# A change to a kernel

A Trainium2 kernel in raw Bass. Each change is traced through the code before it is run; then its result is given, and at the end why.

## The inputs

From the reference program:

~~~python
D_MODEL = 1024
BATCH = 1
SEQ = 256
DEPTH = 2
HEAD_DIM = 64
ROPE_DIM = HEAD_DIM // 4
ROPE_THETA = 500000.0
NORM_EPS = 1e-6
Q_BLOCK = 128
SCALE = HEAD_DIM ** -0.5
NEG = -1e30
FORCE = 1e9
NSA_HEADS = 5
CMP_BLOCK = 32
CMP_STRIDE = 16
CMP_HIDDEN = 128
SLC_BLOCK = 64
SLC_TOPN = 16
WIN = 512
DSA_HEADS = 5
IDX_HEADS = 8
IDX_DIM = 32
IDX_ROPE_DIM = IDX_DIM // 4
DSA_TOPK_MAX = 256
DIL_PAIRS = ((128, 1), (512, 4), (2048, 16))
DIL_HEADS_PER_GROUP = 2
DIL_HEADS = len(DIL_PAIRS) * DIL_HEADS_PER_GROUP
DIL_KEYS = DIL_PAIRS[0][0] // DIL_PAIRS[0][1] + 1
D_MIX = (NSA_HEADS + DSA_HEADS + DIL_HEADS) * HEAD_DIM
D_FF = 2816
CONV_WIDTH = 3
IN_SPLITS = (
    NSA_HEADS * HEAD_DIM,
    HEAD_DIM, HEAD_DIM,
    HEAD_DIM, HEAD_DIM,
    HEAD_DIM, HEAD_DIM,
    3 * NSA_HEADS,
    DSA_HEADS * HEAD_DIM, HEAD_DIM, HEAD_DIM,
    IDX_HEADS * IDX_DIM, IDX_DIM, IDX_HEADS,
    DIL_HEADS * HEAD_DIM, DIL_HEADS * HEAD_DIM, DIL_HEADS * HEAD_DIM,
)
DEPTH_2 = 1
def setup_inputs(seed=0):
    out = dict(first_inputs(seed))
    for name, value in second_inputs(seed + 1).items():
        if name != "x":
            out[name + "_2"] = value
    return out
def setup_inputs(seed=0):
    import zlib
    import numpy as np
    out = dict(_drawn_inputs(seed))
    spreads = {}
    factors = {'cmp_pos': 4.847,
     'conv_b': 3.905,
     'lru_b_a_2': 64.0,
     'lru_b_x_2': 52.181,
     'hgrn_norm_2': 3.982,
     'lru_conv_b_2': 4.097}
    for name, (base, spread) in spreads.items():
        noise = np.random.default_rng([zlib.crc32(name.encode()), seed]).standard_normal(out[name].shape)
        drawn = base * np.exp(spread * noise) if base else spread * noise
        out[name] = jnp.asarray(drawn.astype(out[name].dtype))
    for name, factor in factors.items():
        out[name] = (out[name] * factor).astype(out[name].dtype)
    return out
~~~

## The kernel

This version passes the check below. Parts that the changes do not touch are left out, as marked.

~~~python
from contextlib import ExitStack
from itertools import zip_longest
import numpy as np
import concourse.bass as bass
from concourse import mybir
F32 = mybir.dt.float32
F32R = mybir.dt.float32r
BF16 = mybir.dt.bfloat16
ALU = mybir.AluOpType
ACT = mybir.ActivationFunctionType
AX = mybir.AxisListType
D = 1024
L = 256
# ... lines 14 to 16 left out
CH = 2048
RAW = 4
# ... lines 19 to 57 left out
def stream_plan():
# ... lines 59 to 73 left out
    for k in BRANCHES:
        for half in range(2):
            plan += [("t", 2, "gate", k, q, CH) for q in gates_of(k == BRANCHES[0], half)]
            if k != BRANCHES[0]:
                plan.append(("b", 2, "branch", k, half, CH // 2))
            elif not half:
                plan.append(("b", 2, "branch", k, 0, CH))
    plan += [("t", 2, "out", n, k, CH) for k in range(2) for n in range(2)]
    for j in range(16):
        plan.append(("f", 2, "up", j, 0, CH))
        if j:
            plan.append(("d", 2, "down", j - 1, 0, CH))
    plan.append(("d", 2, "down", 15, 0, CH))
    return plan
class Signal:
    def __init__(self, owner, sem):
        self.owner, self.sem, self.n, self.at = owner, sem, 0, {}
    def __call__(self, *key):
        self.n += 1
        self.at[key] = self.n
        self.owner.prev = (self.sem, self.n)
        return self.sem, 1
    def __getitem__(self, key):
        key = key if isinstance(key, tuple) else (key,)
        if self.owner.counting:
            return self.sem, self.at.get(key, 1)
        return self.sem, self.at[key]
class Queue:
# ... lines 102 to 105 left out
    def wait_ge(self, sem, value):
        if self.seen.get(sem.name, 0) < value:
            self.e.wait_ge(sem, value)
            self.seen[sem.name] = value
# ... lines 110 to 114 left out
def program(nc, wst, prm, msk, prm2, gains, lvl, xt, x, out):
    ctx = ExitStack()
    with ctx:
        def sb(name, shape, dt=F32):
            return ctx.enter_context(nc.sbuf_tensor(name, shape, dt))
        def sem(name):
            return ctx.enter_context(nc.semaphore(name))
        plan = stream_plan()
        tile_at = {entry[1:5]: m for m, entry in enumerate(plan)}
# ... lines 124 to 129 stand in the diff
        X = sb("X", [128, 2, D])
        XN = sb("XN", [128, 2, D])
        hb2 = sb("hb2", [128, 8, 2, L], F32R)
        hh, hl = hb2[:, :, 0, :], hb2[:, :, 1, :]
        gh = sb("gh", [128, 2, 2, L], F32R)
        gl = sb("gl", [128, 2, 2, L], F32R)
# ... lines 136 to 141 stand in the diff
        gb = sb("gb", [128, D])
        rl = sb("rl", [128, 2, 512])
        E = sb("E", [128, 4, 512])
# ... lines 145 to 220 left out
        pr, cv = M[:, 6:8, :], lf
        ua, uu = (E[:, i, :].rearrange("p (f q) -> p f q", f=2) for i in range(2))
        spread_r = rl[:, 1, 0:L]
# ... lines 224 to 229 stand in the diff
            return (mg[:, 0, :, :], mg[:, 1, :, :]) if b else (gh[:, 0, :, :], gl[:, 0, :, :])
        def mixed_at(b):
            if b < 2:
                return gh[:, b, :, :], gl[:, b, :, :]
            return hh[:, 2 * b:2 * b + 2, :], hl[:, 2 * b:2 * b + 2, :]
# ... lines 235 to 238 left out
        def branch_summed(n, half, t):
# ... lines 240 to 242 left out
            return (used if t else half_used), (m,)
# ... lines 244 to 247 left out
        def signals(owner, names):
            return [Signal(owner, sem(n)) for n in names.split()]
        (warm_mm, half_used, used, turned, mm_qk, mm_idx, mm_cmp, mm_kv, mm_cs, mm_score, mm_pt, mm_val, mm_last, mm_ce,
         mm_small, mm_level, spread) = pe_all = signals(
            TQ, "warm_mm half_used used turned mm_qk mm_idx mm_cmp mm_kv mm_cs mm_score mm_pt mm_val mm_last mm_ce "
                "mm_small mm_level spread")
        (hi, squares, diag, hh_done, proj0, qk_a, gate_exp, relu, tanh_h, exped, pt_a, last_v, ce_turned, mix_hh, act,
         ff_low, ff_cc, ff_tanh, gh_done, gated, normed_a) = act_all = signals(
            SQ, "hi squares diag hh_done proj0 qk_a gate_exp relu tanh_h exped pt_a last_v ce_turned mix_hh act "
                "ff_low ff_cc ff_tanh gh_done gated normed_a")
        (lo_v, x_new, mean_sq, hl_done, proj1, roped, qk_v, zeroed, pos_done, scored, cmp_v, maxed, normed, selected,
         mix_hl, pt_v, dve, ff_sum, ff_conv, ff_glu, gl_done, level_w, picked, b_used, divisor) = dve_all = signals(
            VQ, "lo_v x_new mean_sq hl_done proj1 roped qk_v zeroed pos_done scored cmp_v maxed normed selected "
                "mix_hl pt_v dve ff_sum ff_conv ff_glu gl_done level_w picked b_used divisor")
        lo_g, powed, zero_g, roped_g, ones_set, pool = pool_all = signals(GQ, "lo_g powed zero_g roped_g ones_set pool")
        every = [*pe_all, *act_all, *dve_all, *pool_all]
        s_raw = [sem(f"s_raw{i}") for i in range(RAW)]
# ... lines 265 to 270 stand in the diff
        order = [m for m in range(NT) if not is_raw(m)]
        nth = {m: n for n, m in enumerate(order)}
        def landed(m):
            return s_raw[m % RAW], 16 * (m // RAW + 1)
        def on_pool(m):
            _, l, name, j, _, _ = plan[m]
            if l < 2:
                if l == 0 and name == "in" and j == 4:
                    return plan[m][4] == 1
                return name == "out" and (j or plan[m][4]) or name == "in" and j in (2, 3, 5)
            if name == "gate":
                n = BRANCHES.index(j)
                return n == 1 or (plan[m][4] > 0 if n == 0 else (n, plan[m][4]) in ((2, 2), (3, 0), (3, 2)))
            return name == "branch" or name == "out" and j == 0 or name == "tok" and plan[m][4] == 1
        def low_shared(m):
            return plan[m][1] < 2 and plan[m][2:5] == ("out", 0, 0) or plan[m][1:5] == (2, "in", 4, 0)
        def in_halves(m):
            return plan[m][1] == 0 and plan[m][2:5] == ("in", 2, 1)
        def lo_of(m):
            return lo_g if on_pool(m) else lo_v
        def lows(m):
            return (lo_g[m], lo_v[m]) if low_shared(m) else (lo_of(m)[m],)
        def is_last(m):
            return plan[m][1] < 2 and plan[m][2] == "in" and plan[m][3] == 5
        def stacked(m):
            return whi[:, split_slot(m), 0:1024].rearrange("p (k i c) -> p k i c", k=8, i=2)
        def split_slot(m):
            return nth[m] % SPL
# ... lines 299 to 304 left out
        def parts(m):
            return whi[:, split_slot(m), :], wlo[:, split_slot(m), :]
# ... lines 307 to 309 left out
        def tiles_before(m):
            return m + AHEAD + RAW
        R, SW, KB, KD, CT = 0, 9, 11, 12, 18
        IQ, IK, KCV, U = 15, 17, 18, 6
        def full(slot, c, scale=1.0):
            return (c, 128, scale, [(slot, 0, 0, 128)])
# ... lines 316 to 405 left out
        def tensor_program(e):
# ... lines 407 to 411 left out
            def weights_ready(m):
                q.wait_ge(*hi[m])
                for low in lows(m):
                    q.wait_ge(*low)
# ... lines 416 to 439 left out
            def tokens_half(m, t, bank, k0, first, last, ready, high_first=None, between=None,
                            source=lambda k: (hh[:, k, :], hl[:, k, :]), ks=(0, 1, 2, 3)):
                wh, wl = (w.rearrange("p (k c) -> p k c", k=4) for w in parts(m))
# ... lines 443 to 446 left out
                for k in ks:
                    high, low = source(k0 + k)
# ... lines 449 to 461 left out
                if ks[-1] == 3:
                    mm.then_inc(*(used(m) if t else half_used(m)))
            def very_first(m, banks, ready):
                wh, wl = (w.rearrange("p (k c) -> p k c", k=4) for w in parts(m))
                for pair in range(2):
                    for t in range(2):
                        s, o = slice(128 * t, 128 * t + 128), PB[banks[t]][:, :]
                        bank_free(banks[t])
                        for k in (2 * pair, 2 * pair + 1):
                            q.wait_ge(*(hi[m] if k == 3 else hi["quarter", k]))
# ... lines 472 to 474 left out
                for t in range(2):
# ... lines 476 to 479 left out
                    mm.then_inc(*(used(m) if t else half_used(m)))
            def weights_high_first(m, banks, k0, pieces, ready):
                wh, wl = (w.rearrange("p (k c) -> p k c", k=4) for w in parts(m))
# ... lines 483 to 489 left out
                q.wait_ge(*lo_of(m)[m])
                for t in range(2):
# ... lines 492 to 494 left out
                    mm.then_inc(*(used(m) if t else half_used(m)))
# ... lines 496 to 498 left out
            def features(m, bank, j, k0, k1, ready):
                wh, wl = (w.rearrange("p (k c) -> p k c", k=8) for w in parts(m))
# ... lines 501 to 510 left out
                if k1 == 8:
                    mm.then_inc(*(used(m) if j else half_used(m)))
            def features_high_first(m, bank, ready, high):
                wh, wl = (w.rearrange("p (k c) -> p k c", k=8) for w in parts(m))
# ... lines 515 to 517 left out
                for k in range(8):
                    q.wait_ge(*high[k // 2])
                    e.matmul(o, wh[:, k, 0:128], hh[:, k, :], start=k == 0, stop=False)
                    e.matmul(o, wl[:, k, 0:128], hh[:, k, :], start=False, stop=False)
# ... lines 522 to 528 left out
            def wide_features(m, bank, j, k0, k1, ready):
                wh, wl = (w.rearrange("p (k c) -> p k c", k=8) for w in parts(m))
# ... lines 531 to 536 left out
                for k in range(k0, min(k1, 7)):
                    q.wait_ge(*ready[k])
                    e.matmul(both, wh[:, k, s], hb2[:, k, :, :].rearrange("p i q -> p (i q)"), start=k == 0, stop=False)
                    e.matmul(high, wl[:, k, s], hh[:, k, :], start=False, stop=False)
                if k1 == 8:
                    q.wait_ge(*ready[7])
                    e.matmul(high, wl[:, 7, s], hh[:, 7, :], start=False, stop=False)
                    mm = e.matmul(both, wh[:, 7, s], hb2[:, 7, :, :].rearrange("p i q -> p (i q)"), start=False, stop=True)
                    mm.then_inc(*(used(m) if j else half_used(m)))
            def wide_by_k(m, banks, ready, high):
                behind = 2
                wh, wl = (w.rearrange("p (k c) -> p k c", k=8) for w in parts(m))
                blocks = [(slice(j * 128, j * 128 + 128), PB[banks[j]]) for j in range(2)]
                weights_ready(m)
                for i in range(8 + behind):
                    if i < 8:
                        q.wait_ge(*high[i])
                        for s, b in blocks:
                            e.matmul(b[:, 0:L], wl[:, i, s], hh[:, i, :], start=False, stop=False)
                    k = i - behind
                    if k >= 0:
                        q.wait_ge(*ready[k])
                        for j, (s, b) in enumerate(blocks):
                            mm = e.matmul(b[:, :], wh[:, k, s], hb2[:, k, :, :].rearrange("p i q -> p (i q)"), start=False,
                                          stop=k == 7)
                            if k == 7:
# ... lines 563 to 568 stand in the diff
                    bank_free(bank)
                    for k in range(7):
# ... lines 571 to 580 stand in the diff
            def down(m, j, last):
                wh, wl = (w.rearrange("p (k c) -> p k c", k=2) for w in parts(m))
                weights_ready(m)
                q.wait_ge(*gl_done[m])
# ... lines 585 to 587 left out
                for t in range(2):
                    s = slice(128 * t, 128 * t + 128)
                    for k in range(2):
                        ah, al = gh[:, j % 2, k, s], gl[:, j % 2, k, s]
                        for n in range(2):
# ... lines 593 to 595 left out
                            e.matmul(o, ah, wl[:, k, c], start=False, stop=False)
                            mm = e.matmul(o, al, wh[:, k, c], start=False, stop=last and k == 1)
                    mm.then_inc(*(used(m) if t else half_used(m)))
            def down_quarter(l, t, n):
                j = LAST_DOWN[l]
                m = tile_at[l, "down", j, 0]
                wh, wl = (w.rearrange("p (k c) -> p k c", k=2) for w in parts(m))
# ... lines 603 to 605 left out
                for k in range(2):
                    e.matmul(o, gh[:, j % 2, k, s], wh[:, k, c], start=False, stop=False)
                    e.matmul(o, gh[:, j % 2, k, s], wl[:, k, c], start=False, stop=False)
                    mm = e.matmul(o, gl[:, j % 2, k, s], wh[:, k, c], start=False, stop=k == 1)
                mm.then_inc(*(used(m) if t and n else half_used(m, t, n)))
# ... lines 611 to 698 left out
                a0, u0 = tile_at[l, "up", 0, 0], tile_at[l, "up", 11, 0]
# ... lines 700 to 711 left out
                        wide(tile_at[l, "up", j, 0], (0, 1), n2)
                        wide(tile_at[l, "up", 11 + j, 0], (2, 3), n2)
# ... lines 714 to 940 left out
            def second_block():
# ... lines 942 to 1010 left out
                def scan_turned():
                    q.wait_ge(*dve["scan gated"])
# ... lines 1013 to 1054 left out
                def branch(n, half):
                    m = branch_tile(n, half)
                    c = 0 if n else 1024 * half
                    wh, wl = (w[:, c:c + 1024].rearrange("p (k c) -> p k c", k=2) for w in parts(m))
# ... lines 1059 to 1070 left out
                def merged_turned(half):
                    for t in range(2):
                        q.wait_ge(*b_used[3, half, t, "sum"])
# ... lines 1074 to 1094 left out
                merged = [b_used["merged", k // 2] for k in range(8)]
# ... lines 1096 to 1101 left out
                for (t, n), b in DOWNB.items():
                    free[b] = b_used["post1", t, n]
# ... lines 1104 to 1109 left out
                for j in range(16):
                    b = 2 * (j % 2)
                    if j:
                        wide(tile_at[2, "up", j, 0], (b, b + 1), lp)
                    else:
                        wide_by_k(tile_at[2, "up", 0, 0], (0, 1), lp, [hh_done[("lp", 2), "column", k] for k in range(8)])
# ... lines 1116 to 1124 left out
        def scalar_program(e):
            q = SQ
            def split(m):
                if m is None:
# ... lines 1129 to 1131 left out
                if slot_before(m) is not None:
                    q.wait_ge(*used[slot_before(m)])
                if is_last(m):
                    e.activation(stacked(m)[:, :, 0, :], raw[:, m % RAW, 0:w].rearrange("p (k c) -> p k c", k=8),
                                 ACT.Copy).then_inc(*hi(m))
                elif in_halves(m):
                    for c, done in ((0, hi("half", m)), (CH // 2, hi(m))):
# ... lines 1139 to 1145 stand in the diff
                q.wait_ge(*stream_ready(n, t, h))
                e.activation(squared(n, t, h), X[:, t, 512 * h:512 * h + 512], ACT.Square, scale=1.0 / 32,
                             accum_out=norm_of[n][:, 2 * t + h:2 * t + h + 1]).then_inc(*squares(n, t, h))
            def square_half(n, h):
                for t in range(2):
                    square(n, t, h)
            def high_half(n, h, gain):
                q.wait_ge(s_prm, 16)
                for b in (2 * h, 2 * h + 1):
                    q.wait_ge(*turned[n, b])
                    for i in range(2):
                        k = 2 * b + i
                        a = e.activation(hh[:, k, :], PB[TURNB[n[0]][h][b % 2]][:, i * L:i * L + L], ACT.Copy,
                                         scale=gain[:, k:k + 1])
                        if n[0] == "lp":
                            a.then_inc(*hh_done(n, "column", k))
                    if n[0] != "lp":
                        a.then_inc(*hh_done(n, b))
            def diagonal(n):
                q.wait_ge(s_ident, 16)
                for t in range(2):
                    q.wait_ge(*powed[n, t])
                    e.activation(PT[:, 0, 128 * t:128 * t + 128], ident, ACT.Copy,
                                 scale=norm_of[n][:, 6 + t:7 + t]).then_inc(*diag(n, t))
            def layer(l):
                def project(b, t, bank):
                    c0, w = BLOCKS[b]
                    q.wait_ge(*(used if t else half_used)[tile_at[l, "in", b, 1]])
                    q.wait_ge(*powed[("n1", l), t])
                    e.activation(P[:, t, c0:c0 + w], PB[bank][:, 0:w], ACT.Copy,
                                 scale=norm_of["n1", l][:, 6 + t:7 + t]).then_inc(*proj0(l, b, t))
                def transposed(n):
                    b = PAIRB[n]
                    q.wait_ge(*mm_qk[l, n])
                    for i, (c, w, scale, copies) in enumerate(turn_pairs[n]):
                        for slot, r0, r1, rows in copies:
                            a = e.activation(QT[r1:r1 + rows, slot, :], PB[b][r0:r0 + rows, i * L:i * L + L], ACT.Copy,
                                             scale=scale)
                    a.then_inc(*qk_a(l, n))
                def indexer(t):
                    n = 128 * (t + 1)
                    q.wait_ge(*mm_idx[l, t])
                    for h in range(4):
                        if h >= 2:
                            q.wait_ge(*scored[l, t, h - 2])
                        elif t == 0:
                            q.wait_ge(*scored[l, 1, h + 2])
                        e.activation(rl[:, h % 2, 0:2 * n], PB[4 + h][:, 0:2 * n], ACT.Relu,
                                     scale=0.0625).then_inc(*relu(l, t, h))
                def high_laid(b):
# ... lines 1196 to 1199 left out
                    a.then_inc(*hh_done(("n1", 0), b))
                def split_quarter(k):
                    s = slice(512 * k, 512 * k + 512)
                    q.wait_ge(*(landed(0) if k >= 2 else (s_half[0], 16)))
                    e.activation(whi[:, 0, s], raw[:, 0, s], ACT.Copy).then_inc(*(hi(0) if k == 3 else hi("quarter", k)))
                def split_halves(m):
                    for c in range(0, CH, 1024):
                        q.wait_ge(*(landed(m) if c or m > 1 else (s_half[m], 16)))
                        e.activation(whi[:, m, c:c + 1024], raw[:, m, c:c + 1024],
                                     ACT.Copy).then_inc(*(hi(m) if c else hi("half", m)))
# ... lines 1210 to 1236 left out
                e.activation(gs, P[:, :, C_G:C_G + 15], ACT.Exp, scale=-1.0).then_inc(*gate_exp(l))
# ... lines 1238 to 1259 left out
                if l == 0:
                    e.activation(lam6[0], par("lam"), ACT.Abs).then_inc(*act())
                    q.wait_ge(*q.prev)
                    e.activation(lam6[1], lam6[0], ACT.Exp, scale=-1.0).then_inc(*act("lam"))
                for j in range(11):
                    ahead(l, "up", j, 0)
                    for i in range(2):
                        q.wait_ge(*(used if i else half_used)[tile_at[l, "up", j, 0]])
                        if j:
                            q.wait_ge(*ff_conv[l, j - 1])
                        e.activation(ua[:, i, :], PB[i][:, L:2 * L], ACT.Copy).then_inc(*ff_low(l, j, i))
# ... lines 1271 to 1274 left out
                    for i in range(2):
                        f = 2 * j + i
                        e.activation(cc[:, i, :], ua[:, i, :], ACT.Identity, scale=cw[:, 3 * f + 2:3 * f + 3],
                                     bias=cbp[:, f:f + 1]).then_inc(*ff_cc(l, j, i))
                    if j:
                        q.wait_ge(*ff_glu[l, j - 1])
                    for i in range(2):
                        q.wait_ge(*(used if i else half_used)[tile_at[l, "up", 11 + j, 0]])
                        e.activation(uu[:, i, :], PB[2 + i][:, L:2 * L], ACT.Copy).then_inc(*ff_low(l, j, 2 + i))
# ... lines 1284 to 1286 left out
                    e.activation(th[:, :, :], cc[:, :, :], ACT.Tanh, scale=0.5).then_inc(*ff_tanh(l, j))
                    q.wait_ge(*ff_glu[l, j])
                    if j >= 2:
                        q.wait_ge(*used[tile_at[l, "down", j - 2, 0]])
                    e.activation(gh[:, j % 2, :, :], th[:, :, :], ACT.Copy).then_inc(*gh_done(tile_at[l, "down", j, 0]))
                ahead(l, "down", 9, 0)
            def attention(l, transposed, project):
# ... lines 1294 to 1309 left out
                def divided(p):
                    for j in halves_of(p):
# ... lines 1312 to 1318 left out
                        a.then_inc(*normed_a(l, j))
                def turned(p):
                    for j in halves_of(p):
# ... lines 1322 to 1327 left out
                        e.activation(turned_at(j)[:, 0:n], PB[2 + j % 2][:, 0:n], ACT.Copy).then_inc(*pt_a(l, j))
# ... lines 1329 to 1334 left out
                def shared():
                    for j, c, g in third(1):
# ... lines 1337 to 1339 left out
                        if g:
                            a.then_inc(*normed_a(l, j))
                def mixed(b):
                    q.wait_ge(*mm_val[l, 5 if b < 2 else LAST])
                    e.activation(mixed_at(b)[0], PB[4 + b][:, :].rearrange("p (k q) -> p k q", k=2),
                                 ACT.Copy).then_inc(*mix_hh(l, b))
                ahead(l, "in", 2, 0)
                q.wait_ge(*cmp_v[l, "gelu in"])
                e.activation(h3, h2, ACT.Tanh, scale=float(2 * np.sqrt(2.0 / np.pi))).then_inc(*tanh_h(l))
# ... lines 1349 to 1402 left out
            def keep_y(n, src):
                if n >= 2:
                    q.wait_ge(*used[branch_tile(n - 2, 1)])
                e.activation(gh[:, n % 2, :, :], src, ACT.Copy).then_inc(*gh_done("y", n))
            def second_block():
# ... lines 1408 to 1416 left out
                for b in range(4):
                    q.wait_ge(*dve["scaled", b])
                    q.wait_ge(*used[tile_at[2, "tok", 0, b // 2]])
                    e.activation(hh[:, 2 * b:2 * b + 2, :], scaled[:, 2 * b:2 * b + 2, :], ACT.Copy).then_inc(*hh_done("in", b))
                ahead(2, "in", 4, 0)
                for t in range(2):
                    q.wait_ge(*used[tile_at[2, "tok", 0, 1]])
                    e.activation(vt[:, t, :], PB[4 + t][:, 0:256], ACT.Copy, scale=norm_of[n][:, 6 + t:7 + t])
                    q.wait_ge(*dve["half scales"])
                    e.activation(g1[:, t, :], PB[4 + t][:, 256:512], ACT.Tanh,
                                 scale=norm_of[n][:, t:t + 1]).then_inc(*act("tokens", t))
                def scan_branch():
                    ab, l1 = dd
                    q.wait_ge(*used[tile_at[2, "in", 4, 0]])
                    e.activation(ab, halves(6), ACT.Abs).then_inc(*act())
                    q.wait_ge(*q.prev)
                    e.activation(l1, ab, ACT.Exp, scale=-1.0).then_inc(*act())
# ... lines 1434 to 1438 left out
                    q.wait_ge(*used[tile_at[2, "in", 3, 0]])
                    e.activation(qs, halves(7), ACT.Copy).then_inc(*act("q"))
                    q.wait_ge(*act["f"])
                    e.activation(ks, l1, ACT.Identity, scale=-1.0, bias=1.0).then_inc(*act("keys"))
# ... lines 1443 to 1446 left out
                    e.activation(PT[:, :, :], Z[0].rearrange("p h f q -> p h (f q)"), ACT.Copy).then_inc(*act("cleared"))
# ... lines 1448 to 1466 left out
                    for i in range(len(LEVELS)):
# ... lines 1468 to 1471 left out
                        else:
                            last_queries()
                            q.wait_ge(*dve["lru square"])
                            e.activation(xc, xc, ACT.Sqrt, scale=-1.0).then_inc(*act("lru root"))
# ... lines 1476 to 1479 left out
                    for f in range(2):
                        q.wait_ge(*mm_small["between", f])
                        e.activation(sc[:, f, :], PB[4 + f][:, 0:256], ACT.Copy).then_inc(*act("between", f))
                    yield
                    for t in range(2):
                        q.wait_ge(*mm_small["scan", t])
                        q.wait_ge(*b_used[1, 1, 1, "sum"])
# ... lines 1487 to 1499 left out
                q.wait_ge(*used[tile_at[2, "in", 0, 0]])
                for f in range(2):
                    a = e.activation(xc[:, f, :], PB[0][:, 256 * f:256 * f + 256], ACT.Identity,
                                     scale=lcw[:, 4 * f + 3:4 * f + 4], bias=lcb[:, f:f + 1])
                a.then_inc(*act("xc"))
                ahead(2, "in", 1, 0)
                q.wait_ge(*used[tile_at[2, "in", 1, 0]])
# ... lines 1507 to 1510 left out
                e.activation(th[:, :, :], th[:, :, :], ACT.Tanh, scale=float(np.sqrt(2.0 / np.pi))).then_inc(*act("gelu"))
                q.wait_ge(*used[tile_at[2, "in", 2, 0]])
                e.activation(xp, halves(2), ACT.Copy).then_inc(*act("pool in"))
# ... lines 1514 to 1526 left out
                q.wait_ge(*used[tile_at[2, "in", 8, 0]])
                e.activation(pr, halves(0), ACT.Copy).then_inc(*act("conv in"))
# ... lines 1529 to 1539 left out
                def merged_high(half):
                    for b in (2 * half, 2 * half + 1):
                        q.wait_ge(*mm_small["merged", b])
                        e.activation(merged_at(b)[0], halves(MERGEB[half][b % 2]), ACT.Copy,
                                     scale=0.5).then_inc(*hh_done("merged", b))
                going = True
                for n, k in enumerate(BRANCHES):
                    for half in range(2):
                        for qq in gates_of(n == 0, half):
                            if n:
                                ahead(2, "gate", k, qq)
                            elif qq:
# ... lines 1552 to 1555 left out
                            if n == 0 and qq == 0:
                                q.wait_ge(*mm_small["pool"])
                                q.wait_ge(*dve["pool diff"])
                                for f in range(2):
                                    a = e.activation(s4[:, f, :], PB[6][:, 256 * f:256 * f + 256], ACT.Copy,
                                                     scale=psc[:, f:f + 1])
# ... lines 1562 to 1566 left out
                            for t in range(2) if qq % 2 else ():
                                q.wait_ge(*(used if t else half_used)[tile_at[2, "gate", k, qq]])
                                if n >= 2:
                                    q.wait_ge(*(b_used[0, qq // 2, t] if n == 2 else b_used[1, qq // 2, t, "sum"]))
                                e.activation(GT[:, n % 2, t, 512 * (qq // 2):512 * (qq // 2) + 512],
                                             PB[gate_bank(n, qq // 2, t)][:, :], ACT.Tanh,
                                             scale=0.5).then_inc(*gated(n, qq // 2, t))
# ... lines 1574 to 1584 left out
                summed_by = lambda t, n: (used if t else half_used)[tile_at[2, "out", n, 1]]
# ... lines 1586 to 1591 left out
                high_half(n, 0, par2("lp"))
                high_half(n, 1, par2("lp"))
                for j in range(16):
                    ahead(2, "up", j, 0)
# ... lines 1596 to 1601 stand in the diff
                        q.wait_ge(*used[tile_at[2, "down", j - 2, 0]])
                    e.activation(gh[:, j % 2, :, :], z, ACT.Copy).then_inc(*gh_done(tile_at[2, "down", j, 0]))
                    if j:
                        ahead(2, "down", j - 1, 0)
# ... lines 1606 to 1610 left out
            e.activation(nscr[1], half, ACT.Copy).then_inc(*act("first"))
            layer(0)
            layer(1)
            second_block()
# ... lines 1615 to 1621 stand in the diff
                if slot_before(m) is not None:
                    q.wait_ge(*used[slot_before(m)])
                s = slice(CH // 2 if low_shared(m) else 0, w)
                e.tensor_tensor(wlo[:, split_slot(m), s], raw[:, m % RAW, s], whi[:, split_slot(m), s].bitcast(F32),
# ... lines 1626 to 1637 left out
            def low_part(n, b, gain):
                q.wait_ge(*(hh_done[n, "column", 2 * b + 1] if n[0] == "lp" else hh_done[n, b]))
                for i in range(2):
                    k = 2 * b + i
                    e.scalar_tensor_tensor(hl[:, k, :], PB[TURNB[n[0]][b // 2][b % 2]][:, i * L:i * L + L], gain[:, k:k + 1],
                                           hh[:, k, :].bitcast(F32), ALU.mult, ALU.subtract).then_inc(*hl_done(n, k))
# ... lines 1644 to 1646 left out
            def summed(l, j, i, dst):
                if l < 2:
                    q.wait_ge(*ff_low[l, j, i])
                    e.tensor_tensor(dst, PB[i][:, 0:L], dst, ALU.add).then_inc(*ff_sum(l, j, i))
                    return
                q.wait_ge(*(used if i else half_used)[tile_at[l, "up", j, 0]])
                e.tensor_reduce(dst, PB[2 * (j % 2) + i][:, :].rearrange("p (h q) -> p q h", h=2), AX.X,
                                ALU.add).then_inc(*ff_sum(l, j, i))
            def add_out(l, t, n):
                m, xs = tile_at[l, "out", n, 1], X[:, t, 512 * n:512 * n + 512]
                q.wait_ge(*(used if t else half_used)[m])
# ... lines 1658 to 1692 left out
            def layer(l):
                def project(b, bank):
                    c0, w = BLOCKS[b]
                    q.wait_ge(*used[tile_at[l, "in", b, 1]])
# ... lines 1697 to 1745 left out
                def low_laid(b):
                    q.wait_ge(*hh_done[n1, b])
                    for k in (2 * b, 2 * b + 1):
                        e.scalar_tensor_tensor(hl[:, k, :], scaled[:, k, :], par("n10")[:, k:k + 1],
                                               hh[:, k, :].bitcast(F32), ALU.mult, ALU.subtract).then_inc(*hl_done(n1, k))
                def split_quarter(k):
                    s = slice(512 * k, 512 * k + 512)
                    q.wait_ge(*(hi[0] if k == 3 else hi["quarter", k]))
                    e.tensor_tensor(wlo[:, 0, s], raw[:, 0, s], whi[:, 0, s].bitcast(F32),
                                    ALU.subtract).then_inc(*(lo_v(0) if k == 3 else lo_v("quarter", k)))
                def split_halves(m):
                    for c in range(0, CH, 1024):
                        s = slice(c, c + 1024)
                        q.wait_ge(*(hi[m] if c else hi["half", m]))
# ... lines 1760 to 1992 left out
            def attention(l):
# ... lines 1994 to 2053 left out
                def mixed(b):
                    high, low = mixed_at(b)
# ... lines 2056 to 2082 left out
            def second_block():
# ... lines 2084 to 2139 left out
                def scan_branch():
# ... lines 2141 to 2240 left out
                    e.tensor_tensor(yo, yo, g1, ALU.mult).then_inc(*dve("scan gated"))
# ... lines 2242 to 2314 left out
                q.wait_ge(*used[tile_at[2, "in", 9, 0]])
# ... lines 2316 to 2327 left out
                def merged_low(half):
                    for b in (2 * half, 2 * half + 1):
                        high, low = merged_at(b)
                        q.wait_ge(*hh_done["merged", b])
                        e.scalar_tensor_tensor(low, halves(MERGEB[half][b % 2]), 0.5, high.bitcast(F32), ALU.mult,
                                               ALU.subtract).then_inc(*b_used("merged", b))
                going = True
                for n, k in enumerate(BRANCHES):
                    for half in range(2):
# ... lines 2337 to 2354 left out
                        for t in range(2):
# ... lines 2356 to 2358 left out
                            q.wait_ge(*gated[n, half, t])
                            gt, ms = GT[:, n % 2, t, c], MT[:, t, c]
                            e.scalar_tensor_tensor(gt if n else ms, gt, 1.0, PB[branch_bank(n, half, t)][:, :], ALU.add,
                                                   ALU.mult).then_inc(*b_used(n, half, t))
                            if not (n or half or t):
                                next(deep)
                            if n:
                                q.wait_ge(*q.prev)
                                e.tensor_tensor(ms, ms, gt, ALU.add).then_inc(*b_used(n, half, t, "sum"))
# ... lines 2368 to 2385 left out
                for j in range(16):
                    ahead(2, "up", j, 0)
# ... lines 2388 to 2392 left out
                                                       ALU.mult, ALU.mult)
                        v.then_inc(*dve("lp"))
                    z = (cc, th)[j % 2][:, :, :]
                    m = tile_at[2, "down", j, 0]
# ... lines 2397 to 2403 stand in the diff
                        ahead(2, "down", j - 1, 0)
                ahead(2, "down", 15, 0)
                for t in range(2):
                    post_gain("post2", t, 0, 48)
# ... lines 2408 to 2421 left out
        def pool_program(e):
            q = GQ
            def split(m):
                if not on_pool(m) and not low_shared(m):
                    return
                w = CH // 2 if low_shared(m) else plan[m][5]
                q.wait_ge(*(hi["half", m] if in_halves(m) else hi[m]))
                if slot_before(m) is not None:
                    q.wait_ge(*used[slot_before(m)])
                for c in range(0, w, PIECE):
                    s = slice(c, c + PIECE)
                    if c == CH // 2 and in_halves(m):
                        q.wait_ge(*hi[m])
                    if is_last(m):
                        k = slice(c // 64, (c + PIECE) // 64)
                        g = e.tensor_tensor(stacked(m)[:, k, 1, :], raw[:, m % RAW, s].rearrange("p (k c) -> p k c", c=64),
                                            stacked(m)[:, k, 0, :].bitcast(F32), ALU.subtract)
                        continue
                    g = e.tensor_tensor(wlo[:, split_slot(m), s], raw[:, m % RAW, s], whi[:, split_slot(m), s].bitcast(F32),
# ... lines 2441 to 2470 left out
            q.wait_ge(*ff_glu[1, 6])
# ... lines 2472 to 2485 left out
            e.tensor_tensor(r8, ss8, half, ALU.pow).then_inc(*powed("scan"))
            m = ahead_to(m, 2, "out", 1, 1)
            q.wait_ge(*mm_small["scan", 1])
# ... lines 2489 to 2494 stand in the diff
            def load_xt(h):
                e.dma_start(XN[:, h, :].rearrange("p (i c) -> p i c", i=2),
                            xt[2 * h:2 * h + 2].rearrange("i p c -> p i c")).then_inc(s_xt[h], 16)
            def load_halves(m):
                quarters = wst[m].rearrange("(i a) (b c) -> i (a b) c", i=4, b=4)
                for h, landing in enumerate((s_half[m], s_raw[m])):
                    e.dma_start(raw[:, m, 1024 * h:1024 * h + 1024].rearrange("p (i c) -> p i c", i=2),
                                quarters[2 * h:2 * h + 2].rearrange("i p c -> p i c")).then_inc(landing, 16)
            def load(m):
                w = plan[m][5]
# ... lines 2505 to 2510 stand in the diff
                            q.wait_ge(*low)
                e.dma_start(raw[:, m % RAW, 0:w], wst[m, :, 0:w]).then_inc(s_raw[m % RAW], 16)
            e.dma_start(prmt[:, FIRST[0]:FIRST[1]], prm[:, FIRST[0]:FIRST[1]]).then_inc(s_first, 16)
# ... lines 2514 to 2522 left out
            second = tile_at[1, "up", 2, 0]
            outer = tiles_before(tile_at[2, "out", 0, 0])
            ffn = tiles_before(tile_at[2, "up", 0, 0])
            for m in range(RAW, NT):
                if m == RAW:
                    e.dma_start(mskt[:, :, :], msk).then_inc(s_msk, 16)
                if m == tile_at[0, "up", 0, 0]:
# ... lines 2530 to 2534 left out
                if m == outer:
                    q.wait_ge(*b_used["merged", 3])
# ... lines 2537 to 2704 left out
~~~

## The check

Each version is built for the chip and then run in the instruction-level simulator with its race detector on. The run must end, and the outputs must be finite and agree with the reference within bounds. A version can fail by a data race, a semaphore race, a deadlock, NaN or inf, wrong values, a read of memory that it has not written, or a refusal by the build. The simulator fills memory that was never written with NaN and refuses most reads of bytes that still belong to an earlier tile.

## Change 1, to the kernel above

~~~diff
--- before.py
+++ after.py
@@ -124,6 +124,7 @@
         NT = len(plan)
         at, NPRM = param_layout()
         at2, NPRM2 = second_layout()
+        raw_at = -(-nc.sbuf_base // 32) * 32
         raw = sb("raw", [128, RAW, CH])
         whi = sb("whi", [128, SPL, CH], F32R)
         wlo = sb("wlo", [128, SPL, CH], F32R)
@@ -136,6 +137,7 @@
         mg = sb("mg", [128, 2, 2, L], F32R)
         prmt = sb("prmt", [128, NPRM])
         mskt = sb("mskt", [128, 9, 128], BF16)
+        pq_at = nc.sbuf_base
         PQ = sb("PQ", [128, 2 * PCOLS + ROOM])
         P = PQ[:, 0:2 * PCOLS].rearrange("p (t c) -> p t c", t=2)
         QT = PQ[:, 2 * PCOLS:2 * PCOLS + 21 * L].rearrange("p (j q) -> p j q", q=L)
@@ -224,6 +226,10 @@
         scaled = XN[:, :, :].rearrange("p t (k q) -> p (t k) q", q=L)
         gain_sq = XN[:, 0, :]
         ones = PT[:, 1, 0:128]
+        negative = nc.alloc_sbuf_tensor_at("negative", [128, 8 * L], F32R, offset=pq_at + 224)[:, :]
+        negative = negative.rearrange("p (k q) -> p k q", k=8)
+        low_in = [nc.alloc_sbuf_tensor_at(f"low{i}", [128, CH], F32R, offset=raw_at + 4 * CH * i)[:, :] for i in range(RAW)]
+        by_dma = [tile_at[2, "up", j, 0] for j in range(2, 16)]
         def merged_at(b):
             if b >= 2:
                 return hh[:, 2 * b:2 * b + 2, :], hl[:, 2 * b:2 * b + 2, :]
@@ -265,6 +271,10 @@
         s_xt = [sem("s_xt0"), sem("s_xt1")]
         s_x, s_ident = sem("s_x"), sem("s_ident")
         s_prm, s_msk, s_out, s_prm2, s_lvl, s_gb = (sem(n) for n in ("s_prm", "s_msk", "s_out", "s_prm2", "s_lvl", "s_gb"))
+        s_low = [sem(f"s_low{i}") for i in range(2)]
+        def low_landed(m):
+            j = by_dma.index(m)
+            return s_low[j % 2], 16 * (j // 2 + 1)
         s_first, s_half = sem("s_first"), [sem("s_half0"), sem("s_half1")]
         def is_raw(m):
             return plan[m][0] == "raw"
@@ -563,6 +573,9 @@
                                 mm.then_inc(*(used(m) if j else half_used(m)))
             def wide(m, banks, ready):
                 wh, wl = (w.rearrange("p (k c) -> p k c", k=8) for w in parts(m))
+                moving = hh
+                if m in by_dma:
+                    wl, moving = low_in[m % RAW].rearrange("p (k c) -> p k c", k=8), negative
                 blocks = [(slice(j * 128, j * 128 + 128), PB[banks[j]]) for j in range(2)]
                 q.wait_ge(*hi[m])
                 for (s, b), bank in zip(blocks, banks):
@@ -571,10 +584,14 @@
                         q.wait_ge(*ready[k])
                         e.matmul(b[:, :], wh[:, k, s], hb2[:, k, :, :].rearrange("p i q -> p (i q)"), start=k == 0, stop=False)
                 q.wait_ge(*ready[7])
-                q.wait_ge(*lo_of(m)[m])
+                if m in by_dma:
+                    q.wait_ge(*low_landed(m))
+                    q.wait_ge(*act["negative"])
+                else:
+                    q.wait_ge(*lo_of(m)[m])
                 for s, b in blocks:
                     for k in range(8):
-                        e.matmul(b[:, 0:L], wl[:, k, s], hh[:, k, :], start=False, stop=False)
+                        e.matmul(b[:, 0:L], wl[:, k, s], moving[:, k, :], start=False, stop=False)
                 for j, (s, b) in enumerate(blocks):
                     mm = e.matmul(b[:, :], wh[:, 7, s], hb2[:, 7, :, :].rearrange("p i q -> p (i q)"), start=False, stop=True)
                     mm.then_inc(*(used(m) if j else half_used(m)))
@@ -1139,7 +1156,8 @@
                         s = slice(c, c + CH // 2)
                         e.activation(whi[:, split_slot(m), s], raw[:, m % RAW, s], ACT.Copy).then_inc(*done)
                 else:
-                    e.activation(whi[:, split_slot(m), 0:w], raw[:, m % RAW, 0:w], ACT.Copy).then_inc(*hi(m))
+                    e.activation(whi[:, split_slot(m), 0:w], raw[:, m % RAW, 0:w], ACT.Copy,
+                                 scale=-1.0 if m in by_dma else 1.0).then_inc(*hi(m))
             def ahead(*tile):
                 split(two_on(*tile))
             def square(n, t, h):
@@ -1596,6 +1614,9 @@
                     if j == 0:
                         square_half(n, 0)
                         square_half(n, 1)
+                        q.wait_ge(*b_used[3, 1, 1, "sum"])
+                        q.wait_ge(*hh_done[n, "column", 7])
+                        e.activation(negative, hh, ACT.Copy, scale=-1.0).then_inc(*act("negative"))
                     z = (cc, th)[j % 2][:, :, :]
                     q.wait_ge(*ff_glu[2, j])
                     if j >= 2:
@@ -1615,7 +1636,7 @@
         def vector_program(e):
             q = VQ
             def split(m):
-                if m is None or on_pool(m):
+                if m is None or on_pool(m) or m in by_dma:
                     return
                 w = plan[m][5]
                 q.wait_ge(*hi[m])
@@ -2397,7 +2418,7 @@
                     for i in range(2):
                         summed(2, j, i, z[:, i, :])
                     q.wait_ge(*q.prev)
-                    e.scalar_tensor_tensor(z, z, 0.0, z, ALU.max, ALU.mult).then_inc(*ff_glu(2, j))
+                    e.scalar_tensor_tensor(z, z, 0.0, z, ALU.min if j > 1 else ALU.max, ALU.mult).then_inc(*ff_glu(2, j))
                     q.wait_ge(*gh_done[m])
                     e.tensor_tensor(gl[:, j % 2, :, :], z, gh[:, j % 2, :, :].bitcast(F32), ALU.subtract).then_inc(*gl_done(m))
                     if j:
@@ -2489,6 +2510,9 @@
             e.memset(PT[:, 1, :], 0.0).then_inc(*zero_g("sums"))
             root("post1")
             m = ahead_to(m, 2, "down", 15, 0)
+            for m in by_dma:
+                q.wait_ge(*hi[m])
+                e.dma_start(low_in[m % RAW], whi[:, split_slot(m), :].bitcast(F32), accum_op=ALU.add).then_inc(low_landed(m)[0], 16)
             root("post2")
         def sync_program(e):
             q = DQ
@@ -2505,6 +2529,8 @@
                 if m >= RAW:
                     if is_raw(m - RAW):
                         q.wait_ge(*mm_cmp[m - RAW])
+                    elif m - RAW in by_dma:
+                        q.wait_ge(*used[m - RAW])
                     else:
                         q.wait_ge(*hi[m - RAW])
                         for low in lows(m - RAW):
~~~

### Trace

1. The hunks, in order.
 - `raw_at` and `pq_at` record allocation addresses around `raw` and `PQ`.
 - `negative` is an F32R alias at `pq_at + 224`, 8 * 256 * 4 = 8192 bytes. `low_in[i]` are four F32R aliases at `raw_at + 8192*i`. `by_dma` holds the layer-2 up tiles j = 2..15.
 - `s_low[0..1]` and `low_landed` are new.
 - `wide` takes `low_in` and `negative` for those tiles and waits on `low_landed` and `act["negative"]`.
 - The scalar split scales by -1 for them. ACT writes `negative` in trip j = 0.
 - The Vector split skips them, and the activation becomes `ALU.min` for j > 1.
 - Pool issues 14 accumulating DMAs. The sync loader waits on `used[m - RAW]` where that tile is in `by_dma`.

2. Algebra. Let h be the rounded weight. `whi` holds -h, and the DMA adds it to raw, giving raw - h = l in `low_in`. The bank gets -h*(hh, hl) from the `b[:, :]` matmuls and l*(-hh) from `moving`. Their sum is -(h*hh + h*hl + l*hh), the old result negated. `summed(2, ...)` adds both halves, so z = -a. With `ALU.min`, min(-a, 0) * (-a) equals relu(a)^2. Trips 0 and 1 keep +h, `hh` and `ALU.max`; trips 2 and 15 are negated in all three places. The split condition `m in by_dma` and `j > 1` name the same tiles. The values agree.

3. Does the k = 7 closing matmul still match? It uses `wh[:, 7, s]` with `hb2`, negated like k = 0..6. `start=k == 0` is unchanged, so the has_written behaviour is the same.

4. Plan indices. Let u be up 0. Then up 1 = u+1, down 0 = u+2, up 2 = u+3, down 1 = u+4, up 3 = u+5, up 4 = u+7, and up 15 = u+29, followed by down 14 and down 15. From up 1 on, tiles j and j+2 are 4 apart and share a raw slot because `RAW = 4`. From up 1 on, neighbours j and j+1 are two slots apart.

5. Address of `low_in`. `raw` is the next allocation after `raw_at`, rounded up to 32. A slot is CH * 4 = 8192 bytes, equal to `4 * CH * i`, so slot `m % RAW` matches `raw[:, m % RAW, :]`, provided the allocator rounds to 32. `mskt` takes 9*128*2 = 2304 bytes = 72*32, so an aligned start leaves `pq_at` aligned as well.

6. Can the accumulate overtake the load or ACT's read? ACT's split waits `landed(m)` in the left-out head of that function. Its `hi(m)` is attached to the activation that reads raw and writes `whi`. Pool executes `q.wait_ge(*hi[m])` before `dma_start`. The bytes read and rewritten are therefore final, and Vector's split no longer touches them. The accumulate's unprotected read and write, of which the Trainium skill's DMA page warns, has no companion access.

7. Can the next load hit the slot early? `load(u+7)` waits `used[u+3]`. PE increments `used` on the j = 1 closing matmul, after `low_landed(m)` and all reads of `wl`. PE completes matmuls in program order, so that covers both blocks. For up 0 and up 1 the old hi and lo waits remain, and Vector still makes their lows. Down tiles also keep theirs.

8. Can ACT overwrite the `whi` slot while the DMA reads it? The overwriting split waits `used[slot_before(m)]`, which follows PE's `low_landed` wait. Writers of the matching `wlo` slot use the same wait. Closed.

9. Semaphore values. Index 0 (up 2) gives s_low0 >= 16; index 1 gives s_low1 >= 16; index 2 gives s_low0 >= 32; index 13 gives s_low1 >= 112. Could up 4's increments meet up 2's wait? Up 4's DMA waits `hi[u+7]`, which needs its load, which needs `used[u+3]`, which comes after PE passed s_low0 >= 16. Increments and waits alternate. There are seven increments per semaphore: 7 * 16 = 112, matching.

10. Deadlock? Pool reaches the loop after `ahead_to(m, 2, "down", 15, 0)` and `root("post1")`. `on_pool` and `low_shared` name no layer-2 up or down tile, so no split there blocks it, and post1 precedes the FFN. With splits two tiles ahead (`two_on`, body left out), ACT in trip j, for j = 1 to 14, splits up j+1 = u_j + 2, whose load needs at most `used` of up j-1. ACT already waited `ff_glu[2, j-1]`, which needs that `used`. Down j needs only an older tile's hi and lo (for down 15, `used` of up 14), plus earlier loads in the sync queue. `root("post2")` follows the last `hi`, and nothing in the loop waits for it. No cycle appears.

11. `negative`: who writes it, and over what? ACT writes 2048 elements from `hh` after its own `hh_done[n, "column", 7]`, with `n` being ("lp", 2). The columns are issued in order, so the earlier ones are covered. PE waits `act["negative"]` before reading. `hh` gets no printed rewrite during the FFN.

12. Is the region PQ + 224..8415 free? The wait `b_used[3, 1, 1, "sum"]` covers Vector's last GT read and MT write. PE's transposes of MT precede merged, out, post1 and the lp turn that ACT consumed. Whether other FFN scratch overlaps that range lies in the left-out view definitions and cannot be checked here. The 224-byte offset leaves the first 56 columns alone. No printed FFN line writes P there.

13. Legality. The Trainium skill's DMA page allows accumulate only from GpSimd and says a float32r destination always casts, also GpSimd only; this DMA is on `e` of the Pool program. A row is 2048 elements, equal to the stated CCE maximum. Source and destination are both [128, 2048] in SBUF. Writing through the F32R name gives PE an F32R operand; the sum l is small, so rounding it costs about what the old `wlo` rounding did. The skill does not say whether accumulate and this cast combine. ACT may read and write SBUF with scale -1, and two extra semaphores are few beside the 256 on the core, of which some are reserved.

14. Weighing. No certain fault was met. The riskiest access is the accumulate into the live raw slot, closed by `q.wait_ge(*hi[m])` before it and `q.wait_ge(*used[m - RAW])` before the next load. What remains open is the unseen tenancy of PQ and the accumulate with an F32R destination. The forecast is that the version passes.

Verdict before the run: it passes the check (chance of passing: 73 in 100).

### Result

The version read memory that it had not written, or went out of bounds.

~~~text
RuntimeError: Attempt to read data for sbuf tensor low0_50 (id: 30) accessed memory that's potentially conflicting with
  - raw (line 119, 
~~~

## Trying a fix

The message, cut after `raw (line 119,`, says that a read under the name `low0_50` touched bytes that belong to `raw`. The sync loader writes a weight tile through `raw[:, m % RAW, 0:w]`. The Pool DMA with `accum_op=ALU.add` then names `low_in[m % RAW]` as destination, and an accumulate reads its destination before writing it. `low_in`, laid over `raw`, has never been written under its own name at that point, so even correct waits leave the read refused. The repair must give the accumulate a destination already written under its own name. `wlo` fits: it is F32R and its slot is idle for these tiles. ACT can place -h there, and the DMA can add `raw`, giving the same l. `negative` is written whole under its own name before PE reads it, so it does not repeat the slip.

~~~diff
--- before.py
+++ after.py
@@ -125,5 +125,4 @@
         at, NPRM = param_layout()
         at2, NPRM2 = second_layout()
-        raw_at = -(-nc.sbuf_base // 32) * 32
         raw = sb("raw", [128, RAW, CH])
         whi = sb("whi", [128, SPL, CH], F32R)
@@ -229,5 +228,4 @@
         negative = nc.alloc_sbuf_tensor_at("negative", [128, 8 * L], F32R, offset=pq_at + 224)[:, :]
         negative = negative.rearrange("p (k q) -> p k q", k=8)
-        low_in = [nc.alloc_sbuf_tensor_at(f"low{i}", [128, CH], F32R, offset=raw_at + 4 * CH * i)[:, :] for i in range(RAW)]
         by_dma = [tile_at[2, "up", j, 0] for j in range(2, 16)]
         def merged_at(b):
@@ -576,5 +574,5 @@
                 moving = hh
                 if m in by_dma:
-                    wl, moving = low_in[m % RAW].rearrange("p (k c) -> p k c", k=8), negative
+                    moving = negative
                 blocks = [(slice(j * 128, j * 128 + 128), PB[banks[j]]) for j in range(2)]
                 q.wait_ge(*hi[m])
@@ -1157,4 +1155,6 @@
                         e.activation(whi[:, split_slot(m), s], raw[:, m % RAW, s], ACT.Copy).then_inc(*done)
                 else:
+                    if m in by_dma:
+                        e.activation(wlo[:, split_slot(m), 0:w], raw[:, m % RAW, 0:w], ACT.Copy, scale=-1.0)
                     e.activation(whi[:, split_slot(m), 0:w], raw[:, m % RAW, 0:w], ACT.Copy,
                                  scale=-1.0 if m in by_dma else 1.0).then_inc(*hi(m))
@@ -2513,5 +2513,5 @@
             for m in by_dma:
                 q.wait_ge(*hi[m])
-                e.dma_start(low_in[m % RAW], whi[:, split_slot(m), :].bitcast(F32), accum_op=ALU.add).then_inc(low_landed(m)[0], 16)
+                e.dma_start(wlo[:, split_slot(m), :], raw[:, m % RAW, :], accum_op=ALU.add).then_inc(low_landed(m)[0], 16)
             root("post2")
         def sync_program(e):
~~~

The accumulate now reads and writes `wlo`, filled by ACT under that name, and its source is `raw` under the loader's name. ACT waits `used[slot_before(m)]` before overwriting `wlo`, `hi[m]` follows both activations, and `used[m - RAW]` still guards the next load. The algebra and counts stay. The remaining risks are a left-out FFN view reading PQ bytes that `negative` has taken, and the accumulate into F32R. Passing is the likelier outcome. Chance of passing: 74 in 100.

The patched version passed the check.

The run confirms that the aliasing was the fault and that the accumulate into F32R `wlo` and the `negative` overlay on `PQ` pass the check; the patched version was not run on a chip. The patch cures the fault. It gives up forming the low part in the raw slot, at the price of a second ACT activation for each of the 14 tiles. No run tested that activation apart from the DMA change.

## Why change 1 failed

The check refuses most reads of bytes that still belong to another tensor, and an accumulate reads its destination first (the Trainium skill's DMA page). The message is cut and names no instruction; that the refused read is the accumulate's follows from the code, since PE reads `low_in` only after `low_landed(m)`. Before the change, the printed lines write and read the raw slots only as `raw`, and the weights' lows only as `wlo` or the stacked part of `whi`. For the aliasing alone a chip likely sees no harm: if the addresses coincide, `hi[m]` orders load and accumulate, and `used[m - RAW]` orders the next load.

The trace in hindsight. Step 5 is right about the addresses, and step 6 about the ordering, but neither asks under which name the bytes that the accumulate reads had been written. The false step is step 14: its "No certain fault was met" and its forecast took matching addresses and correct waits as enough. The printed code answers that, and the check's statement that it refuses most reads of bytes still belonging to an earlier tile made it decisive.

Step 14 looked for risk in ordering, in PQ's tenancy and in the accumulate with an F32R destination. The patched version keeps both of the last two, the overlay at `pq_at + 224` and an F32R destination, now `wlo`, and it passed. The semaphore and sign counts in steps 2 and 9, and the indices in step 4, hold on recount.

To carry over. When a change lays a second named tensor over live memory, find each read through the new name, counting an accumulating DMA's destination as a read, and check that its bytes were last written under that name. Matching addresses and correct waits do not by themselves satisfy this simulator.
